# A change to a kernel

A Trainium2 kernel in raw Bass. Each change is traced through the code before it is run; then its result is given, and at the end why.

## The inputs

From the reference program:

~~~python
D_MODEL = 2048
BATCH = 1
SEQ = 512
DEPTH = 1
HEAD_DIM = 128
MIX_W = D_MODEL
RET_HEADS = (MIX_W // 2) // HEAD_DIM
RET_W = RET_HEADS * HEAD_DIM
RET_CHUNK = 128
DSA_HEADS = (MIX_W // 2) // HEAD_DIM
DSA_KV_HEADS = 2
DSA_W = DSA_HEADS * HEAD_DIM
DSA_KV_W = DSA_KV_HEADS * HEAD_DIM
IDX_HEADS = 16
IDX_DIM = 64
TOPK_MAX = 256
Q_BLOCK = 128
D_FF = 4 * D_MODEL
N_MOD = 6
IN_SPLITS = (RET_W, RET_W, RET_W, RET_W,
             DSA_W, DSA_KV_W, DSA_KV_W,
             IDX_HEADS * IDX_DIM, IDX_DIM, IDX_HEADS)
IN_WIDTH = sum(IN_SPLITS)
EPS = 1e-6
kernel_name = "hybrid_retention_dsa_adaln_block"
_drawn_inputs = setup_inputs
def setup_inputs(seed: int = 0) -> dict:
    key = jax.random.key(seed)
    ks = jax.random.split(key, 16)
    nrm = jax.random.normal
    f32 = jnp.float32
    return {
        "x": nrm(ks[0], (BATCH, SEQ, D_MODEL), f32),
        "c": nrm(ks[1], (BATCH, D_MODEL), f32),
        "w_ada": nrm(ks[2], (DEPTH, D_MODEL, N_MOD * D_MODEL), f32) * (0.5 * D_MODEL ** -0.5),
        "b_ada": nrm(ks[3], (DEPTH, N_MOD * D_MODEL), f32) * 0.01,
        "norm1_g": 1.0 + 0.02 * nrm(ks[4], (DEPTH, D_MODEL), f32),
        "norm2_g": 1.0 + 0.02 * nrm(ks[5], (DEPTH, D_MODEL), f32),
        "w_in": nrm(ks[6], (DEPTH, D_MODEL, IN_WIDTH), f32) * (D_MODEL ** -0.5),
        "ret_beta": 1.0 + 0.02 * nrm(ks[7], (DEPTH, RET_W), f32),
        "q_norm_g": 1.0 + 0.02 * nrm(ks[8], (DEPTH, HEAD_DIM), f32),
        "k_norm_g": 1.0 + 0.02 * nrm(ks[9], (DEPTH, HEAD_DIM), f32),
        "idx_k_norm_g": 1.0 + 0.02 * nrm(ks[10], (DEPTH, IDX_DIM), f32),
        "dsa_beta": 1.0 + 0.02 * nrm(ks[11], (DEPTH, DSA_W), f32),
        "w_out": nrm(ks[12], (DEPTH, MIX_W, D_MODEL), f32) * (MIX_W ** -0.5),
        "w_mlp1": nrm(ks[13], (DEPTH, D_MODEL, D_FF), f32) * (D_MODEL ** -0.5),
        "w_mlp2": nrm(ks[14], (DEPTH, D_FF, D_MODEL), f32) * (D_FF ** -0.5),
    }
def setup_inputs(seed=0):
    import zlib
    import numpy as np
    out = dict(_drawn_inputs(seed))
    spreads = {}
    factors = {'b_ada': 3.281,
     'norm1_g': 8.0,
     'norm2_g': 21.226,
     'ret_beta': 36.558,
     'q_norm_g': 8.0,
     'k_norm_g': 8.0,
     'idx_k_norm_g': 8.0,
     'dsa_beta': 25.912}
    for name, (base, spread) in spreads.items():
        noise = np.random.default_rng([zlib.crc32(name.encode()), seed]).standard_normal(out[name].shape)
        drawn = base * np.exp(spread * noise) if base else spread * noise
        out[name] = __import__('jax').numpy.asarray(drawn.astype(out[name].dtype))
    for name, factor in factors.items():
        out[name] = (out[name] * factor).astype(out[name].dtype)
    return out
~~~

## The kernel

This version passes the check below. Parts that the changes do not touch are left out, as marked.

~~~python
import math
import numpy as np
import concourse.bass as bass
from concourse import mybir
F32 = mybir.dt.float32
F32R = mybir.dt.float32r
ALU = mybir.AluOpType
ACT = mybir.ActivationFunctionType
P = 128
L = 512
D = 2048
NB = L // P
KT = D // P
FF = 4 * D
HEADS = 8
KV = 2
PER_KV = HEADS // KV
# ... lines 18 to 20 left out
EPS = 1e-6
# ... lines 22 to 29 left out
HI, LO = 0, 1
PASSES = ((HI, HI), (HI, LO), (LO, HI))
V_C, V_N1, V_N2, V_RB, V_DB, V_QG, V_KG, V_IG, V_ROWS = 0, 16, 32, 48, 56, 64, 65, 66, 67
C_ID, C_CAUSAL, C_NEG, C_ONES, C_COS, C_SIN, C_QDEC, C_KDEC, C_END = (
    0, 128, 256, 384, 512, 768, 1024, 1056, 1088)
U_SMALL, U_IQ, U_LOOP, PER_G = 4, 5, 7, 10
# ... lines 36 to 39 left out
Q_SMALL, Q_IQ = 4 * U_SMALL, 4 * U_IQ
U_WO = U_LOOP + KV * PER_G
U_MLP = U_WO + 8
# ... lines 43 to 45 left out
Q_LOOP, Q_WO, Q_MLP = 4 * U_LOOP, 4 * U_WO, 4 * U_MLP
PER_GQ = 4 * PER_G
LOGITS_AT = (20, 24, 28, 32)
TURNS_AT = (23, 27, 30, 35)
OUTS_AT = (24, 28, 31, 36)
Q_TURN_AT = 11
Q_TOPK = 30
# ... lines 53 to 65 stand in the diff
    eng.wait_ge(sem, value)
class Steps:
    def __init__(self, eng, sem):
        self.eng, self.sem, self.n = eng, sem, 0
    def step(self, ins):
        ins.then_inc(self.sem, 1)
        self.n += 1
    def link(self, ins):
        self.step(ins)
# ... lines 75 to 77 left out
def build(nc, x, vecs, b_ada, consts, w_ada, w_in, w_out, w_mlp1, w_mlp2, out):
# ... lines 79 to 85 left out
    XR = 131072
    resid = at("resid", XR, [P, KT, L])
    iqT = at("iqT", XR, [P, 8, L])
    y_raw = at("y_raw", XR, [P, HEADS, L])
    kT = at("kT", XR + 16384, [P, KV, L])
    v_nat = at("v_nat", XR + 20480, [P, NB, KV * P])
    qT = at("qT", XR + 24576, [P, PER_KV, L])
# ... lines 93 to 95 left out
    def small(name, *shape):
        t = at(name, cursor[0], [P, *shape])
        cursor[0] += -(-4 * math.prod(shape) // 32) * 32
        return t
    bias_cols = small("bias_cols", 6 * KT)
    vec = small("vec", V_ROWS + 1)
    mod = small("mod", 6 * KT)
    gain = small("gain", 2, KT)
    csilu = small("csilu", 2, KT)
    half = small("half", 8)
    mx = small("mx", 8)
    sums = small("sums", 8)
    ms = small("ms", 16)
    m8 = small("m8", 8)
# ... lines 110 to 115 stand in the diff
    ada_rows = [at("ada_rows0", RC + 4096, [P, 4, 512]), at("ada_rows1", XR + 24576, [P, 4, 512]),
                at("ada_rows2", XR + 8192, [P, 4, 512])]
    score = at("score", RC + 12288, [P, 1280])
    pT = at("pT", RC + 12288, [P, 1280])
    masks = at("masks", RC + 17408, [P, 1280])
    nat = at("nat", RC + 22528, [P, NB, L])
# ... lines 122 to 130 left out
    junk = at("junk", RC + 34816, [P, L])
# ... lines 132 to 137 left out
    first = [at("ada_first0", 12 * 4096, [P, 2048]), at("ada_first1", 14 * 4096, [P, 2048]),
# ... lines 139 to 151 left out
    pj = nc.alloc_psum_tensor("pj", [P, 4, L], F32)
    pa = nc.alloc_psum_tensor("pa", [P, 4, L], F32)
# ... lines 154 to 157 left out
    sem = nc.alloc_semaphore
# ... lines 159 to 168 left out
    hi_done, lo_done, chunk_used = sem("hi_done"), sem("lo_done"), sem("chunk_used")
    proj_done, proj_free = sem("proj_done"), sem("proj_free")
    rows_turned, rows_taken = sem("rows_turned"), sem("rows_taken")
# ... lines 172 to 175 left out
    ms_ready, rstd_ready = sem("ms_ready"), sem("rstd_ready")
    c_wide_ready = sem("c_wide_ready")
    first_used, first_taken = sem("first_used"), sem("first_taken")
    ada_added = sem("ada_added")
    mod_summed, mod_taken = sem("mod_summed"), sem("mod_taken")
    t_ready, h_hi, h_ready = sem("t_ready"), sem("h_hi"), sem("h_ready")
    ik_ready, ik_turned, ikT_ready = sem("ik_ready"), sem("ik_turned"), sem("ikT_ready")
# ... lines 183 to 189 stand in the diff
    pv_done, y_ready = sem("pv_done"), sem("y_ready")
    yd_hi, yd_ready = sem("yd_hi"), sem("yd_ready")
    qk_turned, qkT_ready = sem("qk_turned"), sem("qkT_ready")
    state_done, state_ready = sem("state_done"), sem("state_ready")
    inner_done, inner_ready = sem("inner_done"), sem("inner_ready")
    o_done, z_ready, z_turned = sem("o_done"), sem("z_ready"), sem("z_turned")
    yr_hi, yr_ready = sem("yr_hi"), sem("yr_ready")
# ... lines 197 to 207 left out
    def unit_source(u):
# ... lines 209 to 218 left out
        else:
            half_, v = divmod(u - U_WO, 4)
# ... lines 221 to 242 left out
    LOGIT_AT = [(0, 0), (1, 0), (0, 128), (2, 0)]
    TURN_AT = [(0, 0), (1, 0), (2, 0), (1, 384)]
# ... lines 245 to 253 left out
    def ada_pieces_at(q):
        return [n for n, at_ in enumerate(ADA_AT) if at_ == q]
# ... lines 256 to 263 left out
    ADA_AFTER, after = {}, 0
    for n in range(2, ADA_PIECES):
        after = max(after, ada_place(n)[2] - 1)
        ADA_AFTER.setdefault(after, []).append(n)
    block = nc.Block()
    with block:
        @block.sync
        def _(sp):
            def ada_piece(n):
                (sec, k), (b, _, freed) = divmod(n, 4), ada_place(n)
                if n == 0:
# ... lines 275 to 280 stand in the diff
                col = 2 * D + 512 * sec
                sp.dma_start(ada_rows[b][:], ada_v[:, 4 * k:4 * k + 4, col:col + 512]).then_inc(ada_landed[b], 16)
            def store(g, gr, tb):
                use = 8 * g + 4 * (gr - GR_RQ) + tb
                sp.wait_ge(stage_ready, use + 1)
                sp.dma_start(ret_dram[gr - 1, P * tb:P * tb + P, 512 * g:512 * g + 512],
                             stage[:, use % 2, :]).then_inc(ret_stored[use % 2], 16)
            def store_nat(kind, g, taken, count):
                sp.wait_ge(taken, count)
                sp.dma_start(ret_dram[kind, :, 512 * g:512 * g + 512].rearrange("(b p) n -> p b n", p=P),
                             nat[:]).then_inc(nat_stored, 16)
            def load_head(k):
                g = k // 4
                if k < 3:
                    sp.wait_ge(y_ready, HEADS)
                    sp.wait_ge(mod_taken, 8 + ADA_SUMS)
                else:
                    sp.wait_ge(z_ready, k - 2)
                for s in range(2):
                    sp.wait_ge(ret_stored[s], 64 * (g + 1))
                sp.wait_ge(nat_stored, 32 * (g + 1))
# ... lines 302 to 317 left out
            def after_unit(u):
                if u == U_WO - 1:
                    for k in range(3):
                        load_head(k)
                    sp.wait_ge(yd_ready, HEADS)
                    sp.wait_ge(xT_stored, 16)
                    sp.dma_start(resid[:], xT_dram).then_inc(resid_landed, 16)
                for k in {U_WO: (3,), U_WO + 1: (4, 5), U_WO + 2: (6, 7)}.get(u, ()):
                    load_head(k)
            def load_unit(u):
# ... lines 328 to 330 left out
                sp.dma_start(dst, unit_source(u)).then_inc(raw_landed[u % 2], 16)
# ... lines 332 to 337 left out
            sp.dma_start(con[:], consts).then_inc(const_landed, 16)
            for s in range(2):
                sp.dma_start(x_nat[:, s, :], x[P * s:P * s + P, :]).then_inc(x_landed[s], 16)
            for t in range(4):
                first_piece(0, t)
            for s in range(2):
                sp.wait_ge(x_turned, 4 * s + 4)
                sp.wait_ge(x_squared, s + 1)
                sp.dma_start(x_nat[:, s, :], x[P * (s + 2):P * (s + 3), :]).then_inc(x_landed[s], 16)
# ... lines 347 to 349 left out
            for cc in range(1, 4):
                for t in range(8):
                    if t == 4:
                        if cc == 1:
                            sp.wait_ge(x_turned, 16)
                            sp.wait_ge(x_squared, 4)
                        load_unit(cc)
                    first_piece(cc, t)
            load_unit(U_SMALL)
# ... lines 359 to 368 stand in the diff
            with sp.Fori(0, STEPS) as c:
                for m in range(PER_C):
                    u = U_MLP + m
                    sp.wait_ge(lo_done, 4 * (u - 1) + 4 * PER_C * c)
                    if m < 4:
                        a, hf = divmod(m, 2)
                        src = w1_v[:, 8 * hf:8 * hf + 8, bass.ds(1024 * c + 512 * a, 512)]
                    else:
                        src = w2_v[:, bass.ds(8 * c, 8), 512 * (m - 4):512 * (m - 3)]
                    sp.dma_start(raw[:, u % 2, :].rearrange("p (k n) -> p k n", k=8),
                                 src).then_inc(raw_landed[u % 2], 16)
        @block.scalar
        def _(act):
            def split_hi(u, j, trip=0):
                need(act, chunk_used, 4 * (u - 1) + j + 1 + 4 * PER_C * trip)
                if j == 0:
                    act.wait_ge(raw_landed[u % 2], 16 * (u // 2 + 1) + 16 * (PER_C // 2) * trip)
                act.activation(split_chunk(w_hi, u, j), raw_chunk(u, j), ACT.Copy).then_inc(hi_done, 1)
            def take_first(cc, sec):
                act.wait_ge(first_used, 8 * cc + 4 * sec + 4)
                need(act, mod_summed, cc)
                act.activation((shift_part if sec else part_rows)[:], pa[:, 3, :], ACT.Copy).then_inc(first_taken, 1)
            def h_high(kt):
                act.wait_ge(t_ready, kt + 1)
                act.activation(h[:, kt, HI, :], tmp1[:, kt % 2, :], ACT.Identity,
                               bias=mod[:, kt:kt + 1]).then_inc(h_hi, 1)
            def softmax_exp(hd):
                act.wait_ge(logits_ready, hd + 1)
                for i in range(NB):
                    at_ = MASK_AT[i]
                    act.activation(prob[:, at_:at_ + span(i)], prob[:, at_:at_ + span(i)], ACT.Exp,
                                   scale=q_rstd(hd % PER_KV)[:, i:i + 1], bias=mx[:, 4 + i:5 + i],
                                   accum_out=sums[:, i:i + 1]).then_inc(exp_done, 1)
            def take_pT(hd):
                for kb in TURN_ORDER:
                    (bank, col), width = TURN_AT[kb], L - P * kb
                    act.wait_ge(p_turned, 3 * hd + bank + 1)
                    act.activation(pT[:, PT_AT[kb]:PT_AT[kb] + width], pa[:, bank, col:col + width],
                                   ACT.Copy).then_inc(pT_ready, 1)
            def take_iq(tile, place, bank, q):
                act.wait_ge(chunk_used, q + 1)
                if place == 0:
                    act.wait_ge(xT_stored, 16)
                    act.wait_ge(h_ready, KT)
                act.activation(iqT[:, tile, :], bank, ACT.Copy).then_inc(iq_ready, 1)
            def take_group(g, group, done):
                for tb in range(NB):
                    if tb < 3:
                        act.wait_ge(proj_done, 3 * (1 + group + 5 * g) + tb + 1)
                    else:
                        act.wait_ge(chunk_used, Q_LOOP + PER_GQ * g + 8 * group + 8)
                    if tb == 0 and group == 0:
                        need(act, nat_stored, 32 * g)
# ... lines 422 to 431 stand in the diff
                    if r in (7, 15):
                        take_group(g, r // 8, proj_free)
                    if r == 39:
                        take_group(g, 4, v_taken)
            def gate_exp(k):
                act.wait_ge(ret_landed[k % 3], 64 * (k // 3 + 1))
                need(act, z_ready, k - 1)
                act.activation(gate_e[k % 2][:], ret[:, k % 3, 0].rearrange("p b d -> p (b d)"), ACT.Exp,
                               scale=-1.0).then_inc(rg_exp, 1)
            def index_relu(n):
                i, hh = ITEMS[n]
                act.wait_ge(idx_done, n + 1)
                need(act, idx_added, n - 1)
                act.activation(stage[:, n % 2, 0:span(i)], pa[:, n % 4, 0:span(i)], ACT.Relu).then_inc(idx_taken, 1)
            def slot(q):
# ... lines 447 to 451 left out
                if Q_IQ + 4 <= q < Q_LOOP:
                    j = q - Q_IQ - 4
                    take_iq(IQ_ORDER[4 + j], 4 + j, pj[:, j, :], q)
                for n in items_at(q + 1):
# ... lines 456 to 470 stand in the diff
                if Q_WO <= q < Q_WO + 16 and q % 2 == 0:
                    for b in range(2):
                        act.wait_ge(qk_turned, q - Q_WO + b + 1)
                        act.activation(qkT[:, b, :], pa[:, b, :], ACT.Copy).then_inc(qkT_ready, 1)
                if Q_WO + 3 <= q < Q_WO + 16 and q % 2:
                    retention_hi((q - Q_WO - 3) // 2)
                if q == Q_WO + 15:
# ... lines 478 to 484 stand in the diff
            for tb in range(NB):
                if tb == 1:
                    act.wait_ge(rows_taken, 2)
                    act.activation(csilu[:, 1, :], vec[:, V_C:V_C + KT], ACT.Exp, scale=-1.0).then_inc(silu_exp, 1)
# ... lines 489 to 491 left out
                need(act, x_squared, tb)
                act.activation(x_junk[:], x_nat[:, tb % 2, :], ACT.Square,
                               accum_out=ms[:, tb:tb + 1]).then_inc(x_squared, 1)
                for q in range(4):
                    act.wait_ge(x_turned, 4 * tb + q + 1)
                    act.activation(resid[:, 4 * q:4 * q + 4, P * tb:P * tb + P],
                                   pj[:, q, :].rearrange("p (k t) -> p k t", k=4), ACT.Copy).then_inc(x_taken, 1)
# ... lines 499 to 521 left out
            def relu_tile(n, c):
                a, j = divmod(n, 4)
                act.wait_ge(chunk_used, 4 * (U_MLP + 2 * a + 1) + j + 1 + 32 * c)
                if isinstance(c, int) and c == 0 and n < 2:
                    act.wait_ge(h2_ready, KT)
# ... lines 527 to 529 left out
            def mid_high(n, c):
                act.wait_ge(sq_ready, 8 * c + n + 1)
                act.activation(mid[:, n, HI, :], sq[:, n % 2, :], ACT.Copy).then_inc(mid_hi, 1)
            def output(t):
                act.wait_ge(out_turned, t + 1)
                need(act, out_stored[t % 2], 16 * (t // 2))
                act.activation(out_nat[:, t % 2, :], (pa if t // 4 % 2 else pj)[:, t % 4, :],
                               ACT.Copy).then_inc(out_ready, 1)
# ... lines 538 to 559 left out
            for s in range(2):
                act.wait_ge(out_stored[s], 16 * KT // 2)
        @block.gpsimd
        def _(pool):
            def split_lo(u, j, trip=0):
                pool.wait_ge(hi_done, 4 * u + j + 1 + 4 * PER_C * trip)
                pool.tensor_tensor(split_chunk(w_lo, u, j), raw_chunk(u, j), split_chunk(w_hi, u, j).bitcast(F32),
                                   ALU.subtract).then_inc(lo_done, 1)
            powers = [0]
            def root(dst, src, width):
                powers[0] += 1
                pool.wait_ge(ms_ready, powers[0])
                pool.tensor_tensor(dst, src, half[:, 0:1].to_broadcast([P, width]), ALU.pow).then_inc(rstd_ready, 1)
            def slot(q):
                if q == Q_SMALL:
# ... lines 575 to 581 stand in the diff
                if q == Q_WO + 15:
                    root(ms[:, 0:NB], ms[:, 0:NB], NB)
            pool.wait_ge(half_set, 1)
            root(ms[:, 0:NB], ms[:, 0:NB], NB)
# ... lines 586 to 592 left out
            root(ms[:, 0:NB], ms[:, 0:NB], NB)
# ... lines 594 to 599 left out
        def _(dve):
            own = Steps(dve, dve_step)
            dve.memset(half[:], -0.5).then_inc(half_set, 1)
            own.step(dve.memset(c_wide[:], 0.0))
            dve.wait_ge(rows_turned, 1)
# ... lines 605 to 610 stand in the diff
            dve.tensor_tensor(csilu[:, 0, :], csilu[:, 1, :], vec[:, V_C:V_C + KT], ALU.mult).then_inc(silu_ready, 1)
            dve.wait_ge(silu_ready, 1)
            own.wait()
            dve.tensor_copy(c_wide[:, :, 0], csilu[:, 0, :]).then_inc(c_wide_ready, 1)
            def take_mod(n):
                col = 2 * KT + 4 * n
                dve.wait_ge(mod_summed, 4 + n + 1)
                dve.tensor_tensor(mod[:, col:col + 4], pa[:, 3, 0:4], bias_cols[:, col:col + 4],
                                  ALU.add).then_inc(mod_taken, 1)
            def take_first_mods(cc):
                dve.wait_ge(mod_summed, cc + 1)
                for sec in range(2):
                    col = KT * (1 - sec) + 4 * cc
                    dve.tensor_tensor(mod[:, col:col + 4], pa[:, 3, 4 * sec:4 * sec + 4], bias_cols[:, col:col + 4],
                                      ALU.add).then_inc(mod_taken, 1)
            def spread(stat, diag, ready_count):
                dve.wait_ge(rstd_ready, ready_count)
                for tb in range(NB):
                    dve.tensor_scalar(diag[:, tb, :], ident, stat[:, tb:tb + 1], None, ALU.mult).then_inc(diag_ready, 1)
# ... lines 630 to 633 left out
            def modulate(kt, which, src, rstd, tmp, shift_col, ready, hi_sem, done, go):
                if go == 0:
                    need(dve, done, kt - 1)
                    dve.scalar_tensor_tensor(tmp[:, kt % 2, :], src[:, kt, :], gain[:, which, kt:kt + 1], rstd,
                                             ALU.mult, ALU.mult).then_inc(ready, 1)
                else:
                    dve.wait_ge(hi_sem, kt + 1)
                    dve.scalar_tensor_tensor(h[:, kt, LO, :], tmp[:, kt % 2, :], mod[:, shift_col + kt:shift_col + kt + 1],
                                             h[:, kt, HI, :].bitcast(F32), ALU.add, ALU.subtract).then_inc(done, 1)
            for cc in range(4):
                if cc == 0:
                    dve.wait_ge(x_squared, NB)
                    dve.tensor_scalar(ms[:, 0:NB], ms[:, 0:NB], 1.0 / D, EPS, ALU.mult, ALU.add).then_inc(ms_ready, 1)
# ... lines 647 to 664 left out
            def mean_square(src, n, width):
                places = L // width
                for i in range(n):
                    if i % places == 0:
                        own.wait()
                    at_ = width * (i % places)
                    own.step(dve.tensor_tensor_reduce(junk[:, at_:at_ + width], src(i), src(i), 1.0, 0.0, ALU.mult, ALU.add,
                                                      ms[:, i:i + 1]))
                own.wait()
                dve.tensor_scalar(ms[:, 0:n], ms[:, 0:n], 1.0 / width, EPS, ALU.mult, ALU.add).then_inc(ms_ready, 1)
# ... lines 675 to 683 left out
            def scale_small():
                dve.wait_ge(rstd_ready, 3)
                for tb in range(NB):
                    for twice in range(2):
                        dve.tensor_scalar(ik2[:, tb, twice, :], ik_nat[:, tb, :], ms[:, tb:tb + 1], None,
                                          ALU.mult).then_inc(ik_ready, 1)
            def take_kv():
                dve.wait_ge(xT_stored, 16)
                for tb in range(NB):
                    bank_ready(U_SMALL - 1, 0, tb)
                    own.step(dve.tensor_copy(k_nat[:, tb, :], pj[:, tb, 0:KV * P]))
                    dve.tensor_copy(v_nat[:, tb, :], pj[:, tb, KV * P:]).then_inc(proj_free, 1)
                own.wait()
                mean_square(lambda i: k_nat[:, i // 2, P * (i % 2):P * (i % 2) + P], 8, P)
            def scale_k():
                dve.wait_ge(rstd_ready, 2)
                for i in range(8):
                    k_i = k_nat[:, i // 2, P * (i % 2):P * (i % 2) + P]
                    dve.tensor_scalar(k_i, k_i, ms[:, i:i + 1], None, ALU.mult).then_inc(k_ready, 1)
            def take_kT():
                for g in range(KV):
                    dve.wait_ge(k_turned, g + 1)
                    dve.tensor_scalar(kT[:, g, :], pa[:, 1 + g, :], vec[:, V_KG:V_KG + 1], None,
                                      ALU.mult).then_inc(kT_ready, 1)
            def take_ikT():
                dve.wait_ge(ik_turned, 1)
                dve.tensor_scalar(ikT[:], pa[:, 0, :], vec[:, V_IG:V_IG + 1], None, ALU.mult).then_inc(ikT_ready, 1)
            def index_item(n):
                i, hh = ITEMS[n]
                dst = score[:, SCORE_AT[i]:SCORE_AT[i] + span(i)]
                src, w_col = stage[:, n % 2, 0:span(i)], w_idx[:, i, hh:hh + 1]
                dve.wait_ge(idx_taken, n + 1)
                if hh == 0:
                    dve.tensor_scalar(dst, src, w_col, None, ALU.mult).then_inc(idx_added, 1)
                else:
                    dve.wait_ge(idx_added, n)
                    dve.scalar_tensor_tensor(dst, src, w_col, dst, ALU.mult, ALU.add).then_inc(idx_added, 1)
            def topk_round(n):
                i, k = 1 + n // (TOPK // 8), n % (TOPK // 8)
                s_i = score[:, SCORE_AT[i]:SCORE_AT[i] + span(i)]
                if k == 0:
                    dve.wait_ge(idx_added, 24 + 8 * i)
                    own.link(dve.tensor_tensor(s_i[:, span(i) - P:], s_i[:, span(i) - P:], neg, ALU.add))
                own.link(dve.max(m8[:], s_i))
                own.link(dve.match_replace(s_i, m8[:], s_i, TAKEN))
# ... lines 729 to 742 stand in the diff
                    use = 8 * g + 4 * (gr - GR_RQ) + tb
                    x3 = pj[:, tb, :].rearrange("p (h d two) -> p h d two", h=4, two=2)
                    s3 = stage[:, use % 2, :].rearrange("p (h d two) -> p h d two", h=4, two=2)
# ... lines 746 to 750 left out
                    need(dve, ret_stored[use % 2], 16 * (use // 2))
                    own.step(dve.tensor_tensor(s3[:, :, :, 0], x3[:, :, :, 0], cos, ALU.mult))
                    own.step(dve.tensor_tensor(s3[:, :, :, 1], x3[:, :, :, 0], sin, ALU.mult))
                    own.step(dve.tensor_tensor(r0, x3[:, :, :, 1], sin, ALU.mult))
                    dve.tensor_tensor(r1, x3[:, :, :, 1], cos, ALU.mult).then_inc(proj_free, 1)
                    own.wait()
                    own.step(dve.tensor_tensor(s3[:, :, :, 0], s3[:, :, :, 0], r0, ALU.subtract))
                    dve.wait_ge(proj_free, 8 + 16 * g + 4 * gr + tb + 1)
# ... lines 759 to 761 left out
                    dve.tensor_tensor(sh, sh, d_, ALU.mult).then_inc(stage_ready, 1)
            def masked_logits(hd):
                for i in (0, 2, 1, 3):
                    bank, col = LOGIT_AT[i]
                    dve.wait_ge(logits_done, 3 * hd + bank + 1)
# ... lines 767 to 772 left out
                dve.scalar_tensor_tensor(mx[:, 4:8], mx[:, 0:4], -1.0, q_rstd(j), ALU.mult,
                                         ALU.mult).then_inc(logits_ready, 1)
            def normalise(hd):
                dve.wait_ge(exp_done, 4 * hd + 4)
                own.link(dve.reciprocal(sums[:, 4:8], sums[:, 0:4]))
                for i in range(NB):
                    p_i = prob[:, MASK_AT[i]:MASK_AT[i] + span(i)]
                    dve.tensor_scalar(p_i, p_i, sums[:, 4 + i:5 + i], None, ALU.mult).then_inc(p_ready, 1)
            def take_y(hd):
                dve.wait_ge(pv_done, hd + 1)
                dve.tensor_scalar(y_raw[:, hd, :], pa[:, 3, :], vec[:, V_DB + hd:V_DB + hd + 1], None,
                                  ALU.mult).then_inc(y_ready, 1)
            def ada_add(n):
                b, uses, _ = ada_place(n)
                dve.wait_ge(ada_landed[b], 16 * uses + 16)
                need(dve, ada_added, n)
                acc = ada_acc[n // 4 % 2]
                if n % 4 == 0:
                    dve.wait_ge(mod_summed, max(4, 3 + n // 4))
                for i in range(4):
                    c_col = csilu[:, 0, 4 * (n % 4) + i:4 * (n % 4) + i + 1]
                    if n % 4 == 0 and i == 0:
                        last = dve.tensor_scalar(acc[:], ada_rows[b][:, i, :], c_col, None, ALU.mult)
                    else:
                        last = dve.scalar_tensor_tensor(acc[:], ada_rows[b][:, i, :], c_col, acc[:], ALU.mult, ALU.add)
                    if i < 3:
                        own.link(last)
                last.then_inc(ada_added, 1)
            rounds_done = 0
# ... lines 802 to 809 stand in the diff
                    scale_k()
                if q == Q_SMALL + 2:
                    take_kT()
# ... lines 813 to 816 left out
                if q == Q_IQ + 2:
                    take_ikT()
                for n in items_at(q):
# ... lines 820 to 829 stand in the diff
                    if r in (23, 31):
                        take_rotated(g, GR_RQ if r == 23 else GR_RK)
                    if r in OUTS_AT:
                        take_y(4 * g + OUTS_AT.index(r))
                    if r in LOGITS_AT:
                        masked_logits(4 * g + LOGITS_AT.index(r))
                    if r - 1 in LOGITS_AT:
                        normalise(4 * g + LOGITS_AT.index(r - 1))
                if Q_TOPK <= q < Q_TOPK + len(ROUNDS):
# ... lines 839 to 849 stand in the diff
                dve.wait_ge(chunk_used, 4 * U_WO + v + 1)
                if v == 0:
                    dve.wait_ge(resid_landed, 16)
                if last:
                    dve.wait_ge(added, v - KT + 1)
                dve.scalar_tensor_tensor(resid[:, t, :], pj[:, t % 4, :], mod[:, 2 * KT + t:2 * KT + t + 1],
                                         resid[:, t, :], ALU.mult, ALU.add).then_inc(added, 1)
                if last:
                    dve.wait_ge(added, v + 1)
                    if t == 0:
                        own.link(dve.tensor_tensor(ss[:], resid[:, t, :], resid[:, t, :], ALU.mult))
                    elif t < KT - 1:
                        own.link(dve.tensor_tensor(sq[:, 0, :], resid[:, t, :], resid[:, t, :], ALU.mult))
                        if t < KT - 2:
                            own.link(dve.tensor_tensor(ss[:], ss[:], sq[:, 0, :], ALU.add))
                        else:
                            dve.tensor_tensor(ss[:], ss[:], sq[:, 0, :], ALU.add).then_inc(ss_ready, 1)
                    else:
                        dve.tensor_tensor(sq[:, 1, :], resid[:, t, :], resid[:, t, :], ALU.mult).then_inc(ss_ready, 1)
# ... lines 869 to 871 left out
            def ret_inner(k):
                dve.wait_ge(inner_done, k + 1)
                dve.tensor_tensor(innerT[:].rearrange("p (n c) -> p n c", n=NB),
                                  pa[:, 3, :].rearrange("p (n c) -> p n c", n=NB),
                                  causal.unsqueeze(1).to_broadcast([P, NB, P]), ALU.mult).then_inc(inner_ready, 1)
            def ret_norm(k):
# ... lines 878 to 884 left out
                dve.tensor_scalar(ms[:, 0:NB], bn2[:, :, 1], EPS, None, ALU.add).then_inc(ms_ready, 1)
                dve.wait_ge(rstd_ready, 6 + k)
                for n in range(NB):
                    own.step(dve.tensor_scalar(z[:, n, :], pa[:, 3, P * n:P * n + P], bn2[:, n, 0:1], ms[:, n:n + 1],
                                               ALU.subtract, ALU.mult))
                own.wait()
                dve.tensor_tensor(z[:], z[:], gate_e[k % 2][:].rearrange("p (b d) -> p b d", b=NB),
                                  ALU.mult).then_inc(z_ready, 1)
            def silu_gate(k):
                e = gate_e[k % 2][:]
                dve.wait_ge(rg_exp, k + 1)
                own.link(dve.tensor_scalar(e, e, 1.0, None, ALU.add))
                own.link(dve.reciprocal(e, e))
# ... lines 898 to 905 stand in the diff
                k, odd = divmod(r, 2)
                if not odd:
                    if k > 0:
                        ret_norm(k - 1)
                    ret_state(k)
                else:
# ... lines 912 to 914 left out
                    if k < HEADS - 1:
# ... lines 916 to 921 left out
            dve.tensor_scalar(ms[:, 0:NB], pa[:, 2, 0:NB], 1.0 / D, EPS, ALU.mult, ALU.add).then_inc(ms_ready, 1)
# ... lines 923 to 929 left out
            def mlp_step(c, last):
                for n in range(9):
                    if n < 8:
# ... lines 933 to 935 left out
                        dve.tensor_tensor(sq[:, n % 2, :], relu[:, n % 2, :], relu[:, n % 2, :],
                                          ALU.mult).then_inc(sq_ready, 1)
                    if n > 0:
                        dve.wait_ge(mid_hi, 8 * c + n)
                        dve.tensor_tensor(mid[:, n - 1, LO, :], sq[:, (n - 1) % 2, :],
                                          mid[:, n - 1, HI, :].bitcast(F32), ALU.subtract).then_inc(mid_ready, 1)
                dve.wait_ge(mid_ready, 8 * c + 8)
                dve.wait_ge(added, 32 + 16 * c)
                for t in range(KT):
                    v, j = divmod(t, 4)
                    dve.wait_ge(chunk_used, 4 * (U_MLP + 4 + v) + j + 1 + 32 * c)
                    dve.scalar_tensor_tensor(resid[:, t, :], (pa if v % 2 else pj)[:, j, :],
                                             mod[:, 5 * KT + t:5 * KT + t + 1], resid[:, t, :], ALU.mult,
                                             ALU.add).then_inc(added, 1)
# ... lines 950 to 952 left out
        def _(pe):
# ... lines 954 to 957 left out
            def turn(dst, src):
                return pe.transpose(dst, src, ident)
            def tokens_chunk(u, j, k0, is_first, is_last, freed, count, items=()):
                pe.wait_ge(lo_done, 4 * u + j + 1)
                for tb in range(NB):
                    if is_first and j == 0 and freed is not None:
                        pe.wait_ge(freed, count + tb + 1)
                    for kk in range(2):
                        kt = k0 + 2 * j + kk
                        cols = slice(512 * kk, 512 * kk + 512)
                        last = product(pj[:, tb, :], [h[:, kt, s, P * tb:P * tb + P] for s in (HI, LO)],
                                       [w_hi[:, j, cols], w_lo[:, j, cols]],
                                       is_first and j == 0 and kk == 0, is_last and j == 3 and kk == 1)
                    if is_last and j == 3 and tb < 3:
# ... lines 972 to 980 stand in the diff
                    if ready is not None:
                        pe.wait_ge(ready, count + kk + 1)
                    last = product(bank, [w[:, j, P * kk:P * kk + P] for w in (w_hi, w_lo)],
# ... lines 984 to 991 stand in the diff
                for q in range(4):
                    need(pe, x_taken, 4 * tb + q - 3)
                    for m in range(4):
                        last = turn(pj[:, q, P * m:P * m + P], x_nat[:, tb % 2, P * (4 * q + m):P * (4 * q + m + 1)])
                    last.then_inc(x_turned, 1)
            def spread(diag, count):
                pe.wait_ge(diag_ready, count)
# ... lines 999 to 1065 left out
            for j in range(4):
# ... lines 1067 to 1073 left out
                for tb in range(NB):
                    if j == 0:
                        pe.wait_ge(proj_free, tb + 1)
# ... lines 1077 to 1082 left out
                last.then_inc(chunk_used, 1)
# ... lines 1084 to 1091 left out
            def bank3_free():
# ... lines 1093 to 1095 left out
                need(pe, y_ready, done["heads"])
                need(pe, qT_ready, done["turns"])
            def later_mod(n):
                pe.wait_ge(ada_added, 4 * n + 4)
# ... lines 1100 to 1102 left out
            def index_item(n):
                i, hh = ITEMS[n]
                rows = slice(IDX_DIM * (hh % 2), IDX_DIM * (hh % 2) + IDX_DIM)
                if n == 0:
                    pe.wait_ge(ikT_ready, 1)
# ... lines 1108 to 1114 stand in the diff
                done["items"] += 1
            for q in range(Q_IQ, Q_LOOP):
                hf, j = divmod(q - Q_IQ, 4)
                if hf == 0:
                    pe.wait_ge(proj_free, 4 + j + 1)
                features_chunk(q, h, 8 * hf, pj[:, j, :], hf == 0, hf == 1, items=items_at(q))
# ... lines 1121 to 1127 left out
            def q_transposes(g):
                pe.wait_ge(proj_free, 8 + 16 * g + 4)
                bank3_free()
                for j in range(PER_KV):
                    for tb in range(NB):
                        last = turn(pa[:, j, P * tb:P * tb + P], nat[:, tb, P * j:P * j + P])
                    last.then_inc(q_turned, 1)
                done["turns"] += 4
            def head_logits(hd):
                g, j = divmod(hd, PER_KV)
                pe.wait_ge(qT_ready, 4 * g + 4)
                need(pe, pT_ready, 4 * hd)
                for i in (0, 2, 1, 3):
                    bank, col = LOGIT_AT[i]
# ... lines 1142 to 1145 left out
            def p_transposes(hd):
                pe.wait_ge(p_ready, 4 * hd + 4)
                need(pe, logits_ready, hd + 1)
                for kb in TURN_ORDER:
                    bank, col = TURN_AT[kb]
# ... lines 1151 to 1165 left out
            for q in range(Q_LOOP, Q_WO):
                g, r = divmod(q - Q_LOOP, PER_GQ)
                group, hf = r // 8, r % 8 // 4
                if group == 0:
                    freed, count = (v_taken, 4 * g - 4) if g else (iq_ready, 4)
                else:
                    freed, count = proj_free, 8 + 16 * g + 4 * (group - 1)
# ... lines 1173 to 1214 left out
            def ret_back(k):
                pe.wait_ge(z_ready, k + 1)
                pe.wait_ge(qkT_ready, 2 * min(k + 2, HEADS))
                for n in range(NB):
                    last = turn(pa[:, 0, P * n:P * n + P], z[:, n, :])
                last.then_inc(z_turned, 1)
            for r in range(32):
                half_, t = divmod(r, KT)
                if r >= 4:
# ... lines 1224 to 1231 stand in the diff
                        if k > 0:
                            ret_out(k - 1)
                        need(pe, yr_ready, k - 1)
                        ret_turn(k)
                    else:
                        ret_inner(k)
                        if k > 0:
# ... lines 1239 to 1245 stand in the diff
                    cols = slice(P * tb, P * tb + P)
                    last = pe.matmul(pa[:, 2, tb:tb + 1], sq[:, 1, cols] if part else ss[:, cols], ones[:, 0:1],
                                     start=part == 0 and tb == 0, stop=part == 1, skip_group_check=True)
            last.then_inc(ss_summed, 1)
            spread(diag2, 2 * NB)
            def output(t):
                pe.wait_ge(added, 32 + KT * (STEPS - 1) + t + 1)
                for tb in range(NB):
                    last = turn((pa if t // 4 % 2 else pj)[:, t % 4, P * tb:P * tb + P], resid[:, t, P * tb:P * tb + P])
                last.then_inc(out_turned, 1)
            def first_unit():
                for kks, banks in (((0, 1, 2, 3), ()), ((4, 5, 6, 7), range(4))):
                    order = [(j, kk) for j in banks for kk in kks] if banks else [(j, kk) for kk in kks for j in range(4)]
                    for j, kk in order:
                        if kk == 0:
                            pe.wait_ge(lo_done, 4 * U_MLP + j + 1)
                        if j == 0:
                            pe.wait_ge(h2_ready, kk + 1)
                        last = product(pj[:, j, :], [w[:, j, P * kk:P * kk + P] for w in (w_hi, w_lo)],
                                       [h[:, kk, s, :] for s in (HI, LO)], kk == 0, False)
                        if kk == 7:
                            last.then_inc(chunk_used, 1)
# ... lines 1268 to 1344 left out
~~~

## The check

Each version is built for the chip and then run in the instruction-level simulator with its race detector on. The run must end, and the outputs must be finite and agree with the reference within bounds. A version can fail by a data race, a semaphore race, a deadlock, NaN or inf, wrong values, a read of memory that it has not written, or a refusal by the build. The simulator fills memory that was never written with NaN and refuses most reads of bytes that still belong to an earlier tile.

## Change 1, to the kernel above

~~~diff
--- before.py
+++ after.py
@@ -53,13 +53,15 @@
 ROUNDS = (2, 2, 2, 2, 3, 4, 3, 3, 2, 3, 3, 3, 3, 3, 3, 3, 4)
 Q_INDEX = 24
 INDEX_ITEMS = (6, 6, 6, 6, 4, 4, 4, 4, 4, 4)
-Q_ADA = 20
+Q_ADA = 16
 ADA_SUMS = 16
 ADA_PIECES = 4 * ADA_SUMS
-ADA_AT = [q for q in range(Q_ADA, Q_WO) if q < Q_LOOP or (q - Q_LOOP) % PER_GQ not in (7, 8, 23, 24, 31, 32)][:ADA_PIECES]
+ADA_REST = (32, 35, 38, 41, 44, 47, 51, 52, 59, 60, 91, 92)
+ADA_AT = [q for q in range(Q_ADA, Q_WO) if q not in ADA_REST][:ADA_PIECES]
 ADA_SUM_AT = [next(q for q in range(ADA_AT[4 * n + 3] + 2, Q_WO) if (q - Q_LOOP) % PER_GQ not in (11, 24, 28, 31, 36))
               for n in range(ADA_SUMS)]
-ADA_EARLY, ADA_LATE = range(1, 16, 2), range(17, 62, 2)
+ADA_EARLY = [n for n in range(ADA_PIECES) if n % 2 and ADA_AT[n] < Q_LOOP + Q_TURN_AT - 1]
+ADA_LATE = [n for n in range(ADA_PIECES) if n % 2 and Q_LOOP + Q_TURN_AT - 1 <= ADA_AT[n] < Q_LOOP + PER_GQ + 23]
 def need(eng, sem, value):
     if isinstance(value, int) and value <= 0:
         return
@@ -110,6 +112,7 @@
     bn6 = small("bn6", NB, 6)
     bn2 = small("bn2", NB, 2)
     w_idx = small("w_idx", NB, IDX_HEADS)
+    q_gain = small("q_gain", 8)
     RC = RB + 4352 + 2048
     part_rows = at("part_rows", RC, [P, L])
     ada_acc = [part_rows, at("ada_acc1", RC + 2048, [P, L])]
@@ -183,7 +186,7 @@
     k_ready, k_turned, kT_ready = sem("k_ready"), sem("k_turned"), sem("kT_ready")
     iq_ready, idx_done, idx_taken = sem("iq_ready"), sem("idx_done"), sem("idx_taken")
     idx_added = sem("idx_added")
-    q_turned, qT_ready = sem("q_turned"), sem("qT_ready")
+    q_squared, q_turned, qT_ready = sem("q_squared"), sem("q_turned"), sem("qT_ready")
     rg_exp, stage_ready = sem("rg_exp"), sem("stage_ready")
     logits_done, logits_ready = sem("logits_done"), sem("logits_ready")
     exp_done, p_ready, p_turned, pT_ready = sem("exp_done"), sem("p_ready"), sem("p_turned"), sem("pT_ready")
@@ -275,6 +278,7 @@
                     sp.wait_ge(first_used, 32)
                 if n == ADA_EARLY[0]:
                     sp.wait_ge(xT_stored, 16)
+                    sp.wait_ge(t_ready, KT)
                 if n == ADA_LATE[0]:
                     sp.wait_ge(idx_done, len(ITEMS))
                 need(sp, ada_added, freed)
@@ -359,10 +363,9 @@
             ada_piece(0)
             sp.wait_ge(x_taken, 16)
             sp.dma_start(xT_dram, resid[:]).then_inc(xT_stored, 16)
+            ada_piece(1)
             for u in range(U_IQ, U_MLP):
                 load_unit(u)
-                if u == U_IQ:
-                    ada_piece(1)
                 for q in range(4 * (u - 2), 4 * (u - 1)):
                     slot(q)
                 after_unit(u - 2)
@@ -422,10 +425,19 @@
                         act.wait_ge(ik_turned, 1)
                     if tb == 0 and group == 1:
                         act.wait_ge(q_turned, 4 * g + 4)
-                        act.wait_ge(ms_ready, 4 + g)
                     if tb == 0 and group == 4:
                         act.wait_ge(p_turned, 12 * g + 12)
                     act.activation(nat[:, tb, :], pj[:, tb, :], ACT.Copy).then_inc(done, 1)
+            def square_q(g, tb):
+                if tb == 0 and g > 0:
+                    act.wait_ge(logits_ready, PER_KV * g)
+                for j in range(PER_KV):
+                    act.activation(junk[:, P * j:P * j + P], nat[:, tb, P * j:P * j + P], ACT.Square,
+                                   accum_out=ms[:, 4 * tb + j:4 * tb + j + 1]).then_inc(q_squared, 1)
+            def take_qT(g):
+                for j in range(PER_KV):
+                    act.wait_ge(q_turned, 4 * g + j + 1)
+                    act.activation(qT[:, j, :], pa[:, j, :], ACT.Copy, scale=q_gain[:, 0:1]).then_inc(qT_ready, 1)
             def before_split(q):
                 if Q_LOOP <= q < Q_WO:
                     g, r = divmod(q - Q_LOOP, PER_GQ)
@@ -456,15 +468,20 @@
                     index_relu(n)
                 if Q_LOOP <= q < Q_WO:
                     g, r = divmod(q - Q_LOOP, PER_GQ)
+                    if r in (7, 8, 9, 10):
+                        square_q(g, r - 7)
+                    if r == Q_TURN_AT:
+                        take_qT(g)
                     if r in LOGITS_AT:
                         softmax_exp(4 * g + LOGITS_AT.index(r))
                     if r in TURNS_AT:
                         take_pT(4 * g + TURNS_AT.index(r))
-                if q == Q_WO - 1:
-                    act.wait_ge(chunk_used, Q_WO)
+                if q == Q_WO - 3:
+                    act.wait_ge(chunk_used, Q_WO - 4)
                     act.wait_ge(y_ready, HEADS)
                     for t in range(HEADS):
-                        act.activation(h[:, 8 + t, HI, :], y_raw[:, t, :], ACT.Copy).then_inc(yd_hi, 1)
+                        act.activation(h[:, t, HI, :], y_raw[:, t, :], ACT.Copy).then_inc(yd_hi, 1)
+                if q == Q_WO - 1:
                     gate_exp(0)
                 if Q_WO < q < Q_WO + 14 and q % 2:
                     gate_exp((q - Q_WO + 1) // 2)
@@ -478,7 +495,7 @@
                     retention_hi(7)
             def retention_hi(k):
                 act.wait_ge(z_turned, k + 1)
-                act.activation(h[:, k, HI, :], pa[:, 0, :], ACT.Copy,
+                act.activation(h[:, 8 + k, HI, :], pa[:, 0, :], ACT.Copy,
                                scale=vec[:, V_RB + k:V_RB + k + 1]).then_inc(yr_hi, 1)
             act.dma_start(rows[0:96, 0, :], b_ada).then_inc(rows_landed, 16)
             act.dma_start(rows[0:V_ROWS, 1, :], vecs).then_inc(rows_landed, 16)
@@ -575,7 +592,7 @@
                     root(ms[:, 0:8], ms[:, 0:8], 8)
                 if q == Q_IQ:
                     root(ms[:, 0:NB], ms[:, 0:NB], NB)
-                if Q_LOOP <= q < Q_WO and (q - Q_LOOP) % PER_GQ == 8:
+                if Q_LOOP <= q < Q_WO and (q - Q_LOOP) % PER_GQ == 13:
                     root(ms[:], ms[:], 16)
                 if Q_WO + 2 <= q < Q_WO + 16 and q % 2 == 0:
                     root(ms[:, 0:NB], ms[:, 0:NB], NB)
@@ -605,6 +622,8 @@
             dve.tensor_copy(bias_cols[:], pa[:, 0, 0:96]).then_inc(rows_taken, 1)
             dve.wait_ge(rows_turned, 2)
             dve.tensor_copy(vec[:, 0:V_ROWS], pa[:, 1, 0:V_ROWS]).then_inc(rows_taken, 1)
+            dve.wait_ge(rows_taken, 2)
+            own.step(dve.tensor_scalar(q_gain[:, 0:1], vec[:, V_QG:V_QG + 1], float(P) ** -0.5, None, ALU.mult))
             dve.wait_ge(silu_exp, 1)
             own.link(dve.tensor_scalar(csilu[:, 1, :], csilu[:, 1, :], 1.0, None, ALU.add))
             own.link(dve.reciprocal(csilu[:, 1, :], csilu[:, 1, :]))
@@ -729,14 +748,9 @@
                 if k == TOPK // 8 - 1:
                     own.link(dve.tensor_scalar(masks[:, MASK_AT[i]:MASK_AT[i] + span(i)], s_i, 0.5 * (TAKEN + DROP),
                                                DROP, ALU.is_gt, ALU.mult))
-            def square_q(g):
-                dve.wait_ge(proj_free, 8 + 16 * g + 4)
-                mean_square(lambda i: nat[:, i // 4, P * (i % 4):P * (i % 4) + P], 16, P)
-            def take_qT(g):
-                for j in range(PER_KV):
-                    dve.wait_ge(q_turned, 4 * g + j + 1)
-                    dve.tensor_scalar(qT[:, j, :], pa[:, j, :], vec[:, V_QG:V_QG + 1], float(P) ** -0.5, ALU.mult,
-                                      ALU.mult).then_inc(qT_ready, 1)
+            def mean_q(g):
+                dve.wait_ge(q_squared, 16 * g + 16)
+                dve.tensor_scalar(ms[:], ms[:], 1.0 / P, EPS, ALU.mult, ALU.add).then_inc(ms_ready, 1)
             def take_rotated(g, gr):
                 dec = C_QDEC if gr == GR_RQ else C_KDEC
                 for tb in range(NB):
@@ -802,8 +816,6 @@
             for q in range(Q_WO):
                 for n in ada_sum_at(q - 1):
                     take_mod(n)
-                for n in ada_pieces_at(q):
-                    ada_add(n)
                 if q == Q_SMALL - 1:
                     take_kv()
                 if q == Q_SMALL + 1:
@@ -820,10 +832,8 @@
                     index_item(n)
                 if q >= Q_LOOP:
                     g, r = divmod(q - Q_LOOP, PER_GQ)
-                    if r == 7:
-                        square_q(g)
-                    if r == Q_TURN_AT:
-                        take_qT(g)
+                    if r == 12:
+                        mean_q(g)
                     if r == 18:
                         if g == 0:
                             own.link(dve.tensor_copy(masks[:, 0:P], neg))
@@ -839,11 +849,13 @@
                     for _ in range(ROUNDS[q - Q_TOPK]):
                         topk_round(rounds_done)
                         rounds_done += 1
+                for n in ada_pieces_at(q):
+                    ada_add(n)
             dve.wait_ge(mod_taken, 8 + ADA_SUMS)
             fold(0, 1, 4 * KT, V_N2, KT)
             for t in range(HEADS):
                 dve.wait_ge(yd_hi, t + 1)
-                dve.tensor_tensor(h[:, 8 + t, LO, :], y_raw[:, t, :], h[:, 8 + t, HI, :].bitcast(F32),
+                dve.tensor_tensor(h[:, t, LO, :], y_raw[:, t, :], h[:, t, HI, :].bitcast(F32),
                                   ALU.subtract).then_inc(yd_ready, 1)
             def add_out(v, last):
                 t = v % KT
@@ -898,8 +910,8 @@
                 own.link(dve.tensor_tensor(e, e, ret[:, k % 3, 0].rearrange("p b d -> p (b d)"), ALU.mult))
             def ret_low(k):
                 dve.wait_ge(yr_hi, k + 1)
-                dve.scalar_tensor_tensor(h[:, k, LO, :], pa[:, 0, :], vec[:, V_RB + k:V_RB + k + 1],
-                                         h[:, k, HI, :].bitcast(F32), ALU.mult, ALU.subtract).then_inc(yr_ready, 1)
+                dve.scalar_tensor_tensor(h[:, 8 + k, LO, :], pa[:, 0, :], vec[:, V_RB + k:V_RB + k + 1],
+                                         h[:, 8 + k, HI, :].bitcast(F32), ALU.mult, ALU.subtract).then_inc(yr_ready, 1)
             silu_gate(0)
             for r in range(16):
                 add_out(r, False)
@@ -972,9 +984,10 @@
                         last.then_inc(proj_done, 1)
                     if tb == NB - 1:
                         last.then_inc(chunk_used, 1)
-                    for n in items[slice(*((0, 1), (1, 2), (2, 4), (4, 4))[tb])]:
-                        index_item(n)
-            def features_chunk(q, src, k0, bank, start, stop, ready=None, count=0, trip=0, items=()):
+                    if tb % 2 == 0:
+                        for n in items[tb:tb + 2]:
+                            index_item(n)
+            def features_chunk(q, src, k0, bank, start, stop, ready=None, count=0, trip=0, items=(), last_head=None):
                 j = q % 4
                 pe.wait_ge(lo_done, q + 1 + 32 * trip)
                 for kk in range(8):
@@ -984,8 +997,12 @@
                                    [src[:, k0 + kk, s, :] for s in (HI, LO)], start and kk == 0, stop and kk == 7)
                     if kk == 7:
                         last.then_inc(chunk_used, 1)
-                    for n in items[kk - 1:kk] if kk else ():
-                        index_item(n)
+                    if last_head is not None and kk == 5:
+                        ret_back(last_head)
+                    if kk in (1, 3, 6):
+                        first = 2 * (1, 3, 6).index(kk)
+                        for n in items[first:first + 2]:
+                            index_item(n)
             pe.wait_ge(const_landed, 16)
             def turn_x(tb):
                 pe.wait_ge(x_landed[tb % 2], 16 * (tb // 2 + 1))
@@ -1108,7 +1125,8 @@
                     pe.wait_ge(kT_ready, KV)
                 if n % 4 == 3:
                     pe.wait_ge(mod_taken, done["mods"])
-                need(pe, idx_taken, n - 3)
+                if n % 2 == 0:
+                    need(pe, idx_taken, n - 2)
                 pe.wait_ge(iq_ready, 4 if n < 24 else 8)
                 pe.matmul(pa[:, n % 4, 0:span(i)], iqT[rows, hh // 2, P * i:P * i + P], ikT[rows, 0:span(i)],
                           start=True, stop=True).then_inc(idx_done, 1)
@@ -1224,8 +1242,9 @@
                     pe.wait_ge(added, r - 3)
                 if r < 4:
                     pe.wait_ge(v_taken, 4 + r + 1)
-                features_chunk(4 * U_WO + r, h, 8 * (1 - half_), pj[:, t % 4, :], True, True,
-                               (yd_ready if half_ == 0 else yr_ready) if t == 0 else None)
+                features_chunk(4 * U_WO + r, h, 8 * half_, pj[:, t % 4, :], True, True,
+                               (yd_ready if half_ == 0 else yr_ready) if t == 0 else None,
+                               last_head=HEADS - 1 if r == KT else None)
                 if r < 16:
                     k, odd = divmod(r, 2)
                     if not odd:
@@ -1239,7 +1258,6 @@
                             ret_back(k - 1)
                 if r == 15:
                     ret_out(7)
-                    ret_back(7)
             for part in range(2):
                 pe.wait_ge(ss_ready, part + 1)
                 for tb in range(NB):
~~~

### Trace

1. Hunks in order.
- Schedule: `Q_ADA = 16`, `ADA_REST`, `ADA_AT`, and `ADA_EARLY`/`ADA_LATE` as lists, choosing when and into which `ada_rows` buffer a piece goes.
- New tile `q_gain`; new semaphore `q_squared`.
- SP: a `t_ready` wait for the first early piece; `ada_piece(1)` moves ahead of the unit loop.
- ACT: `take_group` loses `act.wait_ge(ms_ready, 4 + g)`; new `square_q` (reads `nat`, writes `junk`, `ms`) and `take_qT` (reads `pa` banks 0..3, writes `qT`); the `yd_hi` block moves to `Q_WO - 3`; `yd` goes to `h[:, t]` and retention to `h[:, 8 + k]`.
- GpSimd: the root of `ms` goes from r = 8 to r = 13.
- DVE: writes `q_gain`; `mean_q` replaces `square_q`/`take_qT`; `ada_add` runs last in each slot; the low parts of `h` swap halves.
- PE: index items come in pairs, `idx_taken` is waited on even n only, `k0` becomes `8 * half_`, and `ret_back(7)` moves inside a chunk.

2. Constants. Q_LOOP = 28, PER_GQ = 40, Q_WO = 108. `ADA_AT` starts at 16. Slots 16..31 hold n = 0..15; then 33, 34, 36, 37 hold n = 16..19. Slots 16..89 are 74 slots less ten excluded (32, 35, 38, 41, 44, 47, 51, 52, 59, 60), which gives 64, so the last piece is at q = 89. Its sum falls at 91, where r = 23, which is allowed. `ADA_EARLY` is the odd n with slot below 38, so 1..19; `ADA_LATE` starts at 21. The late buffer `ada_rows2` covers XR+8192..16383, which is `y_raw` heads 4..7. Head 4 is written at r = 24 of g = 1 (q = 92), after 89, and DVE's `take_mod(15)` ahead of it in that slot waits for the sum of the last piece. That place is consistent.

3. Index pairing. For even n, `need(pe, idx_taken, n - 2)` covers items 0..n-3. Item n reuses the bank of n-4 and item n+1 that of n-3, both covered. `items[tb:tb + 2]` at tb 0 and 2 emits four items; kk 1, 3, 6 emit six. None is lost.

4. Output projection. Half 0 still waits on `yd_ready` and half 1 on `yr_ready`. Producer and consumer swap together: `h[:, t]` with `k0 = 0`, `h[:, 8 + k]` with `k0 = 8`. The weight order need not change. Writing `h[:, 0..7]` after `chunk_used >= Q_WO - 4` means chunk r = 35 is done; by `hf = r % 8 // 4`, chunks 36..39 have hf = 1. The `k0` of those calls is not printed, but hf is consistent with the upper half. For `ret_back(7)` at kk = 5 of r = 16: kk = 6 needs `yr_ready` 7 and kk = 7 needs 8, and `ret_back(7)` is issued before kk = 7. No cycle shows there.

5. `q_gain`. It is written by DVE after `rows_taken` 2 and read by ACT at r = 11. DVE later raises `silu_ready` after own waits, and the Fori-free chain to ACT is long. The scale `[:, 0:1]` is a legal [P, 1] operand. Nothing is suspect.

6. `ms`. ACT writes columns 4·tb+j with `accum_out`; `q_squared` reaches 16 per group, and `mean_q` waits 16g + 16. Then comes `ms_ready`, then the root at r = 13. For g = 1 the rewrite waits `logits_ready` 4, which head 3's `mx[:, 4:8]` raises after its `q_rstd` read. ACT's own reads of it are `softmax_exp`; DVE's `normalise` waits `exp_done` before `p_ready`, PE turns after that, and ACT's `take_pT` waits `p_turned`. For g = 0, `ik_turned` follows `scale_small`. Ordered.

7. Does `square_q` see finished `nat`? In slot r = 7 (q = 35 for g = 0) `take_group(g, 0, proj_free)` issues `act.activation(nat[:, tb, :], pj[:, tb, :], ACT.Copy).then_inc(done, 1)` for tb 0..3, and then `square_q(g, 0)` reads `nat[:, 0, :]`. The removed DVE code had `dve.wait_ge(proj_free, 8 + 16 * g + 4)`. The new function has no wait on `proj_free`; its only wait is for g > 0 and is on `logits_ready`. The waits between are `proj_done` and `chunk_used` counts for chunk 35, which PE raises without waiting on this copy: PE meets the group 0 `proj_free` counts only in chunk r = 8. The split in slot 35 has j = 3, so its `raw_landed` wait does not apply. The start of ACT's `slot` is not printed. So the ACT copy and the ACT read are same-engine with no semaphore. The Trainium skill on synchronization says engines are deeply pipelined; for VectorE it states that AWS's compiler treats a same-engine read-after-write as needing a semaphore, and it reports a stale ScalarE accumulator output. A strict FIFO queue is issue order, which does not establish landed data.

8. `junk`. `square_q` writes `junk[:, P*j:...]` for tb = 0, and the same columns again for tb = 1, 2, 3 at r = 8, 9, 10. Only `mean_q` at r = 12 waits on `q_squared`; ACT never does. The comparable loop at the start does guard this: `need(act, x_squared, tb)` before the next `x_junk` Square, which for tb = 1 orders nothing else on printed lines. DVE's `mean_square` likewise calls `own.wait()` whenever columns of `junk` repeat. So the four rounds are unordered writes to the same bytes.

9. `qT` against `ada_rows1`. Both sit at XR + 24576 and span 8 KiB (4·512·4 bytes each). Formerly DVE both read the rows in `ada_add` and wrote `qT`. Now ACT writes `qT` at r = 11 (q = 39), waiting only for `q_turned`. Assuming early pieces use buffer 1, DVE reads n = 17 at q = 34 and n = 19 at q = 37. Does `q_turned` imply those reads? PE's `q_transposes` waits `proj_free` 12 (raised by ACT) and `bank3_free`. The last sum due before then is n = 3, needing `ada_added` 16. The sum needing 20 is at q = 40, since 39 has r = 11 and is excluded. So nothing printed makes ACT wait for `ada_added` 18 or 20. DVE also runs top-k rounds in these slots and can lag. `ada_place` and part of `bank3_free` are not printed, so this one is less certain than steps 7 and 8.

10. Removed `ms_ready` wait before group 1. Its purpose was that DVE had finished reading `nat`. The squares are now on ACT, so no other engine's read but PE's transposes remains, and `q_turned` covers those.

11. Weighing. The earliest fault is the unordered ACT copy and ACT square on `nat[:, 0, :]` at q = 35, followed by repeated `junk` writes at q = 36 and the ACT write of `qT` over rows DVE may still read at q = 39. None needs a particular schedule to be unordered. Values could still come out right, and no cycle of waits or illegal operand was found. The forecast is a data race report.

Verdict before the run: it fails with a data race (chance of passing: 9 in 100).

### Result

The version failed with a data race.

~~~text
RaceCondition: Single-core race (core 0)
READ(nat_82) without proper synchronization with prior op WRITE(nat_82) which is Activation instruction #143, but this READ is only synchronized with Activation instructions through #140.
Prior Instruction I-923 : ACT Activation wait:S[ik_turned]>=1 out=[dt.float32@nat_82_set:[[2048, 128], [1, 512]]] in=[dt.float32@pj_set:[[2048, 128], [1, 512]], 0, 1, 0] func=ActivationFunctionType.Copy  update:S[proj_free]++1
Current Instruction I-932 : ACT Activation out=[dt.float32@junk_92_set:[[512, 128], [1, 128]], dt.float32@ms_68_set:[[16, 128], [1, 1]]] in=[dt.float32@nat_82_set:[[2048, 128], [1, 128]], 0, 1, 0] func=ActivationFunctionType.Square  update:S[q_squared]++1
~~~

## Trying a fix

Steps 7, 8 and 9 found it. Step 7 is the message: I-932, the Square of `nat_82`, follows copy #143 while synchronized only through #140. Repair: `proj_free` at 8 + 16 * g + 4, `q_squared` before each `junk` round, and `ada_added` before `qT` overwrites early rows.

~~~diff
--- before.py
+++ after.py
@@ -430,4 +430,7 @@
                     act.activation(nat[:, tb, :], pj[:, tb, :], ACT.Copy).then_inc(done, 1)
             def square_q(g, tb):
+                if tb == 0:
+                    act.wait_ge(proj_free, 8 + 16 * g + 4)
+                need(act, q_squared, 16 * g + 4 * tb)
                 if tb == 0 and g > 0:
                     act.wait_ge(logits_ready, PER_KV * g)
@@ -436,4 +439,6 @@
                                    accum_out=ms[:, 4 * tb + j:4 * tb + j + 1]).then_inc(q_squared, 1)
             def take_qT(g):
+                if g == 0:
+                    act.wait_ge(ada_added, ADA_EARLY[-1] + 1)
                 for j in range(PER_KV):
                     act.wait_ge(q_turned, 4 * g + j + 1)
~~~

All four group 0 copies are counted at 12 for g = 0 and 28 for g = 1 before a Square reads `nat`. Each `junk` round waits for the earlier ones. `ada_added` 20 puts the last early read, at slot 37, before the `qT` write at 39. Every wait looks back to earlier slots, so a deadlock is unlikely. The left-out `ada_place`, or a later race hidden so far, remains the main risk, yet a pass is more likely than not. Chance of passing: 77 in 100.

The patched version passed the check.

The pass confirms that, with the three waits in place, no race or deadlock shows; the patched version was not run on a chip. The `proj_free` wait cures the reported fault. It waits for all four copies, though the squares of tb = 0 read only the first; the later rounds read the others. The `q_squared` and `ada_added` waits were not tested alone. The forecast's "Every wait looks back to earlier slots" is false: at r = 7, the `proj_free` wait counts copies issued in the same slot.

## Why change 1 failed

The message shows it: a read needs a wait that covers the write before it, or an explicit drain, even when both are on ACT. Before the change, DVE's `square_q` had that wait, and the move to ACT dropped it.

Harm on a chip is unclear. The Trainium skill's VectorE page reports stale same-engine reads on VectorE and of a ScalarE accumulator output; this is a ScalarE tile copy, with the tb = 1..3 copies in between.

The trace in hindsight. The forecast of a data race was right, and for the right cause. Step 7 decided it and holds: "The new function has no wait on `proj_free`". The result settles that step's doubt about the unprinted start of `slot`: nothing there synchronised the copy with the read.

Step 8's `junk` rewrites and step 9's `qT` over `ada_rows1` are not in the message. The patched version adds a wait for each, so the runs do not show whether either would have been reported by itself.

Steps 2 and 9 lean on the unprinted `ada_place`, step 9 also on the left-out part of `bank3_free`, and step 4 on an unprinted `k0`.

To carry over. When work moves to the engine that produces its input, check that the wait on the producer's semaphore moves too, because this checker did not accept queue order for a same-engine read after write. Then recheck scratch and aliased buffers whose old writer shared an engine with their reader.
